# A change to a kernel

A Trainium2 kernel in raw Bass. Each change is traced through the code before it is run; then its result is given, and at the end why.

## The inputs

From the reference program:

~~~python
D_MODEL = 1024
BATCH = 1
SEQ = 256
DEPTH = 2
HEAD_DIM = 64
N_HEADS = D_MODEL // HEAD_DIM
N_HEADS_A = N_HEADS // 4
N_HEADS_B = N_HEADS // 4
N_HEADS_C = N_HEADS - N_HEADS_A - N_HEADS_B
WIDTH_A = N_HEADS_A * HEAD_DIM
WIDTH_B = N_HEADS_B * HEAD_DIM
WIDTH_C = N_HEADS_C * HEAD_DIM
DIFF_DIM = HEAD_DIM // 2
ROPE_THETA = 500000.0
ROPE_FRACTION = 4
Q_BLOCK = 128
MOBA_BLOCK = 256
MOBA_TOPK = 3
MOBA_Q_CHUNK = 32
DILATED_PATTERNS = ((128, 1), (512, 4), (2048, 16))
SW_BLOCK = 128
D_FF = ((8 * D_MODEL // 3 + 255) // 256) * 256
CONV_WIDTH = 3
EPS = 1e-6
NEG_INF = -1e30
DEPTH_2 = 1
SSM_WIDTH = D_MODEL // 2
SSM_GROUP = 16
SSM_GROUPS = SSM_WIDTH // SSM_GROUP
SSM_STATE = 64
DT_MIN = 1e-3
DT_MAX = 1e-1
ATTN_HEADS = 8
ATTN_KV_HEADS = 2
ATTN_WIDTH = ATTN_HEADS * HEAD_DIM
IDX_HEADS = 8
IDX_DIM = 32
TOPK_MAX = 256
ROPE_THETA_2 = 10000.0
NEG_BIG = -1e30
PEER_HEADS = 8
PEER_KEYS = 128
PEER_EXPERTS = PEER_KEYS * PEER_KEYS
PEER_KEY_DIM = 128
PEER_TOPK = 16
def setup_inputs(seed=0):
    out = dict(first_inputs(seed))
    for name, value in second_inputs(seed + 1).items():
        if name != "x":
            out[name + "_2"] = value
    return out
def setup_inputs(seed=0):
    import zlib
    import numpy as np
    out = dict(_drawn_inputs(seed))
    spreads = {}
    factors = {'a_re_2': 200.0,
     'norm_f_g_2': 22.961,
     'a_im_2': 32.4,
     'log_dt_2': 34.992,
     'b_re_2': 35.432,
     'b_im_2': 35.992,
     'c_re_2': 38.952,
     'c_im_2': 38.976}
    for name, (base, spread) in spreads.items():
        noise = np.random.default_rng([zlib.crc32(name.encode()), seed]).standard_normal(out[name].shape)
        drawn = base * np.exp(spread * noise) if base else spread * noise
        out[name] = __import__('jax').numpy.asarray(drawn.astype(out[name].dtype))
    for name, factor in factors.items():
        out[name] = (out[name] * factor).astype(out[name].dtype)
    return out
~~~

## The kernel

This version passes the check below. Parts that the changes do not touch are left out, as marked.

~~~python
import math
from contextlib import ExitStack
import numpy as np
import concourse.bass as bass
from concourse import mybir
F32 = mybir.dt.float32
F32R = mybir.dt.float32r
I32 = mybir.dt.int32
U32 = mybir.dt.uint32
BF16 = mybir.dt.bfloat16
ALU = mybir.AluOpType
ACTF = mybir.ActivationFunctionType
# ... lines 13 to 38 left out
    def up(self, *events):
        self.n += self.step
        for ev in events:
            self.values[ev] = self.n
        return self.sem
# ... lines 44 to 46 left out
    def wait_ge(self, signal, *events):
        if not events:
            value = signal.n
        elif self.counting:
            value = 0
        else:
            value = max(signal.values[ev] for ev in events)
        if value > self.met.get(signal.name, 0):
            self.met[signal.name] = value
            self.e.wait_ge(signal.sem, value)
class Count:
    def then_inc(self, sem, n):
        return self
# ... lines 60 to 65 left out
def tcols(t):
    return slice(t * 128, (t + 1) * 128)
ALLC = slice(0, 256)
def program(nc, x_d, pos_d, consts_d, smalls_d, win_d, wout_d, wup_d, wdown_d, rows_d, wu_d, wqkv_d, wqk_d, wga_d, wsm_d,
            wglu_d, wsu_d, wau_d, wout2_d, wpq_d, keys_d, ut_d, vt_d, out_d, spill_d):
    with ExitStack() as ctx:
        def scoped(where, name, n, dt=F32):
            return where.enter_context(nc.sbuf_tensor(name, [128, n], dt))
        xs = scoped(ctx, "xs", 2048)
# ... lines 75 to 111 left out
        H_s = scoped(ctx, "H", 32768)
        sc_oh = ExitStack()
        oh_s = scoped(sc_oh, "oh", 1024)
# ... lines 115 to 117 left out
        banks = [ctx.enter_context(nc.psum_tensor(f"bank{i}", [128, 512], F32)) for i in range(8)]
        def signal(name, step=1):
            return Signal(ctx.enter_context(nc.semaphore(name)), name, step)
        pe_out, act_out, dve_out, pool_out = [signal(n) for n in ("pe_out", "act_out", "dve_out", "pool_out")]
# ... lines 122 to 127 left out
        plan, first = [], {}
# ... lines 129 to 143 left out
        stage("wqkv", quarters(wqkv_d[0]) + quarters(wqkv_d[1]))
        stage("wqk", [(wqk_d, 320, True)])
        stage("wga", sum([quarters(wga_d[n]) for n in range(4)], []))
        stage("wglu", [(wglu_d[n], 1024, True) for n in range(2)])
        stage("wsu", quarters(wsu_d[0]) + quarters(wsu_d[1]))
        stage("wau", quarters(wau_d[0]) + quarters(wau_d[1]))
        stage("wout2", quarters(wout2_d[0]) + quarters(wout2_d[1]))
        stage(("row", "f", 2), [(rows_d[6], 1024, False)])
        stage("wpq", [(wpq_d[n], 1024, True) for n in range(16)])
        stage("keys", [(keys_d[:, h * 1024:h * 1024 + 1024], 1024, False) for h in range(2)])
        n_early = len(plan)
        stage("ut", [(ut_d[n], 1024, True) for n in range(128)])
        stage("vt", [(vt_d[n], 1024, True) for n in range(128)])
        stage(("row", "o"), [(rows_d[7], 1024, False)])
        n_units = len(plan)
        slot = [i % 6 if i < n_early else (i - n_early) % 4 for i in range(n_units)]
        held, halves_of, before, halved = [], [], {}, {}
        for i in range(n_units):
            held.append(before.get(slot[i]))
            halves_of.append(halved.get(slot[i]))
            before[slot[i]] = i
            if plan[i][2]:
                halved[slot[i]] = i
        until, a = [], 0
        for i in range(n_units):
# ... lines 169 to 176 stand in the diff
            if first["ut"] <= i < first["ut"] + J_GATE:
                lower.append("p")
            elif first["ut"] <= i < first["vt"]:
                lower.append("d")
            elif i >= first["ut"]:
                lower.append("dp"[i % 2])
            elif i >= first["wpq"]:
                lower.append("dp"[i % 2])
            elif i >= first["wglu"] - 2:
                lower.append("p")
            elif d2:
                lower.append("d")
            else:
                L = 0 if i < first["row", "n", 1] else 1
                if first["row", "n", L] + 7 <= i < first["wdown", L] - 5 and not (L == 0 and i < first["win", 0] + 6):
                    lower.append("ddp"[i % 3])
                elif first["wdown", L] <= i < first["wdown", L] + 14:
                    lower.append("p")
                elif first["wdown", L] + 14 <= i < first["wdown", L] + NTILE:
                    lower.append("d")
                else:
                    lower.append("dp"[i % 2])
        def raw_of(i):
            return raws[slot[i]][:, 0:plan[i][1]]
        def high_of(i):
# ... lines 202 to 210 left out
        x = xs[:, :].rearrange("p (t d) -> p t d", t=2)
# ... lines 212 to 234 left out
        iob = stat(64).bitcast(BF16)
# ... lines 236 to 302 left out
            for h in range(8):
                o = 64 * (h % 2)
                maps2.append((t + 1, qT2[o:o + 64, h // 2, tcols(t)], qT2[o:o + 64, 4 + h // 4, 0:128 * t + 128],
                              [proj[:, k, 640 + 64 * (h // 4):704 + 64 * (h // 4)] for k in range(2)],
                              mask2[t][:, 0:128 * t + 128], 0.125, 4 + t, 64 * h, t))
        H = H_s[:, :].rearrange("p (j t) -> p j t", j=128)
        R_AT = 16800
        assert R_AT >= K_W - 128 + S_W + 8192 + 6144
        r_at = [R_AT]
        def RT(n):
            r_at[0] += n
            assert r_at[0] <= 32768
            return H_s[:, r_at[0] - n:r_at[0]]
        pqT = RT(4096).rearrange("p (n t) -> p n t", n=16)
        S = RT(4096).rearrange("p (t n c) -> p t n c", t=2, n=16)
        v16 = RT(256).rearrange("p (n k) -> p n k", n=16)
        i16 = RT(256).bitcast(U32).rearrange("p (n k) -> p n k", n=16)
        if16 = RT(256).rearrange("p (n k) -> p n k", n=16)
        tops = RT(128).rearrange("p (h k) -> p h k", h=8)
        pos = RT(128).bitcast(U32).rearrange("p (h k) -> p h k", h=8)
        pa, pb = RT(128), RT(128)
        pau, pbu = RT(128).bitcast(U32), RT(128).bitcast(U32)
        gt = RT(128).rearrange("p (h k) -> p h k", h=8)
        zs = RT(8)
        sel = RT(256).rearrange("p (a n) -> p a n", a=2)
        cand = RT(2048).rearrange("p (h c) -> p h c", h=8)
# ... lines 329 to 337 stand in the diff
            return (0, 1, 4, 5)[j % 4]
        def gated_before(j):
            return min(max(j - J_GATE, 0), N_GR)
        bank_of = {}
        def ps(*item):
            return banks[bank_of[item]][:, :]
        def quad(bank, n=4):
            return bank[:, 0:n * 128].rearrange("p (k c) -> p k c", k=n)
        down_order = [(f, t) for f in range(NTILE - 4) for t in range(2)]
        down_order += [(f, t) for t in range(2) for f in range(NTILE - 4, NTILE)]
        att_steps = [[] for _ in range(24)]
        c = 0
        for k in range(8, 24):
            for _ in range(1 + k % 2):
                att_steps[k].append(c)
                c += 1
        N_ATT = len(maps1)
        def sp(q):
            for i in range(n_units):
                j = held[i]
                if j is not None and plan[j][2]:
                    q.wait_ge(lo_out(j), ("lo", j))
                elif j is not None:
                    q.wait_ge(used_by(j), ("used", j))
                q.e.dma_start(raw_of(i), plan[i][0]).then_inc(slot_in[slot[i]].up(("raw", i)), 16)
            for t in range(2):
                q.wait_ge(dve_out, ("fin", t))
# ... lines 365 to 371 stand in the diff
                return list(of)[turn[0] % len(of)]
# ... lines 373 to 381 stand in the diff
                return m
            def mm3(out, lhs, rhs, start, stop, ready=None):
                n = len(lhs)
                for i in range(n):
                    if ready:
                        ready(i)
                    for j, (a, b) in enumerate(((0, 0), (0, 1), (1, 0))):
                        m = p.e.matmul(out, lhs[i][a], rhs[i][b], start=start and i == 0 and j == 0, stop=stop and i == n - 1 and j == 2)
                return m
            def unit(i):
                if plan[i][2]:
                    p.wait_ge(lo_out(i), ("lo", i))
                else:
                    p.wait_ge(slot_in[slot[i]], ("raw", i))
            def turned(st, src, ncol, ts, after, of=range(8)):
                for t in ts:
                    for q in range(ncol // 4):
                        b = rot(of)
                        claim(b)
                        p.wait_ge(*after(t))
                        for k in range(4):
                            m = p.e.transpose(banks[b][:, k * 128:k * 128 + 128], src[:, t, (4 * q + k) * 128:(4 * q + k + 1) * 128], ids[:, :])
                        m.then_inc(pe_out.up(("T", st, t, q)), 1)
                        bank_of["T", st, t, q] = b
                        emptied[b] = (dve_out, ("hT", st, t, q))
            def by_tokens(tag, u0, n_slabs, cw, nu, kper, off, ready, empties, of=range(8), skew=(), between=None):
                for n in range(n_slabs):
# ... lines 409 to 412 left out
                    for h, t in order:
# ... lines 414 to 420 left out
                        m = mm3(banks[b][:, 0:cw], [hT(off + h * kper + k, tcols(t)) for k in range(kper)],
                                [unit_pair(i, k, kper, slice(0, cw)) for k in range(kper)], h == 0, h == nu - 1,
                                lambda k: ready(t, h * kper + k))
                        if h == nu - 1:
                            bank_of[tag, n, t] = b
                            emptied[b] = empties(n, t)
                            m.then_inc(pe_out.up(("mm", tag, n, t), ("used", i) if t else None), 1)
# ... lines 428 to 431 left out
            def by_features(tag, u0, n_slabs, kt, c2, off, ready, empties):
                for n in range(n_slabs):
                    i = u0 + n
                    unit(i)
                    for c in range(c2):
                        b = rot()
                        claim(b)
                        m = mm3(banks[b][:, 0:256], [unit_pair(i, k, kt, tcols(c)) for k in range(kt)],
                                [hT(off + k, ALLC) for k in range(kt)], True, True, ready)
                        bank_of[tag, c2 * n + c] = b
                        emptied[b] = empties(c2 * n + c)
                        m.then_inc(pe_out.up(("mm", tag, c2 * n + c), ("used", i) if c == c2 - 1 else None), 1)
# ... lines 444 to 450 left out
            def scores(tag, maps, i, ready):
# ... lines 452 to 455 left out
                mm(banks[b][:, 0:128 * nk], [(qT, kT)]).then_inc(pe_out.up(("sc", tag, i)), 1)
                emptied[b] = (dve_out, ("msk", tag, i))
            def weights_turned(tag, maps, buf, i):
# ... lines 459 to 461 left out
                for k in range(maps[i][0]):
                    m = p.e.transpose(banks[b][:, 128 * k:128 * k + 128], buf[:, 1024 + 256 * (i % NB) + 128 * k:1152 + 256 * (i % NB) + 128 * k], ids[:, :])
                m.then_inc(pe_out.up(("eT", tag, i)), 1)
                emptied[b] = (act_out if i % 2 else dve_out, ("eTc", tag, i))
            def weighted(tag, maps, buf, i):
# ... lines 467 to 470 left out
                mm(banks[ob][:, oc:oc + 64], [(buf[:, 2048 + 256 * (i % NB) + 128 * k:2176 + 256 * (i % NB) + 128 * k], v[k]) for k in range(nk)]
# ... lines 472 to 474 left out
            for L in range(DEPTH):
# ... lines 476 to 481 left out
                def qk_turned(js, roped):
                    for j in js:
# ... lines 484 to 486 left out
                        for s in range(2):
                            for t in range(2):
                                m = p.e.transpose(banks[b][:, s * 256 + t * 128:s * 256 + t * 128 + 128], qkv[:, t, qk_cols[j + s]:qk_cols[j + s] + 128], ids[:, :])
                        m.then_inc(pe_out.up(("qkT", L, j)), 1)
                        bank_of["qkT", L, j] = b
                        emptied[b] = (act_out if j // 2 % 2 else dve_out, ("qkT", L, j))
                def att_step(c):
# ... lines 494 to 499 left out
                    for i, tag in ((15, "A"), (23, "B"), (31, "C"), (39, "C")):
                        if c - 4 == i:
                            emptied[maps1[i][6]] = (dve_out, ("mix", L, tag, maps1[i][0] - 1, "ps"))
                    if c - 4 == 7:
                        emptied[maps1[7][6]] = (dve_out, ("mix", L, "A", 0, "ps"))
# ... lines 505 to 510 left out
                for k in range(24):
                    next(slabs)
# ... lines 513 to 527 left out
                for f in range(NTILE):
                    b = rot()
                    claim(b)
                    for half in range(2):
                        i = first["wup", L] + 2 * f + half
                        unit(i)
                        m = mm3(banks[b][:, 256 * half:256 * half + 256], [unit_pair(i, k, 8, tcols(0)) for k in range(8)],
# ... lines 535 to 537 left out
                    emptied[b] = (dve_out, ("conv", L, f, 1))
                acc = [[rot() for _ in range(2)] for _ in range(2)]
                for f, t in down_order:
# ... lines 541 to 543 left out
                    for n in range(2):
# ... lines 545 to 548 left out
                        m = mm3(banks[b][:, :], [(yTh[:, f, tcols(t)], yTl[:, f, tcols(t)])], [unit_pair(i, 0, 1, slice(n * 512, (n + 1) * 512))],
                                f == 0, f == NTILE - 1)
                        if f == NTILE - 1:
                            bank_of["down", L, t, n] = b
                            emptied[b] = (dve_out, ("xd", L, t, n))
# ... lines 554 to 560 left out
            for j in range(2):
# ... lines 562 to 564 left out
                for i in range(4):
                    m = p.e.transpose(banks[b][:, i * 128:(i + 1) * 128], Br[j][:, 4 * i:4 * i + 4, :].rearrange("p n c -> p (n c)"), ids[:, :])
                m.then_inc(pe_out.up(("BT", j)), 1)
                bank_of["BT", j] = b
                emptied[b] = (act_out if j else dve_out, ("BT", j))
# ... lines 570 to 575 left out
            def state_in(n):
# ... lines 577 to 581 left out
                for j in range(2):
                    m = mm(banks[b][:, 256 * j:256 * j + 256], [(BT[o:o + 32, j, n // 4, :], uT[o:o + 32, n // 4, :])])
                m.then_inc(pe_out.up(("bu", n)), 1)
                bank_of["bu", n] = b
                emptied[b] = (dve_out, ("prod", n))
            def state_out(n):
# ... lines 588 to 593 left out
                for j, l in enumerate((Cr, nCi)):
                    m = p.e.matmul(banks[yb][o:o + 32, 0:256], l[:, 32 * n:32 * n + 32], states[n % 2][:, j, :], start=j == 0, stop=j == 1, tile_position=(0, o))
                m.then_inc(pe_out.up(("ys", n)), 1)
                bank_of["ys", n // 4] = yb
                emptied[yb] = (dve_out, ("gy", n // 4))
            state_in(0)
            for n in range(16):
# ... lines 601 to 604 left out
                next(fill)
            state_out(15)
            for _ in range(4):
                next(fill)
            for j in (8, 6, 0, 2, 4):
# ... lines 610 to 613 left out
                for s in range(ns):
                    for t in range(2):
                        m = p.e.transpose(banks[b][:, s * 256 + t * 128:s * 256 + t * 128 + 128], srcs2[j + s][:, t, :], ids[:, :])
                m.then_inc(pe_out.up(("qT2", j)), 1)
                bank_of["qT2", j] = b
                emptied[b] = (act_out, ("qT2", j))
            def chosen(t):
                for h in range(8):
# ... lines 622 to 625 left out
                    mm(banks[b][:, 0:128 * t + 128], [(qT2[o:o + 32, 6 + h // 4, tcols(t)], qT2[o:o + 32, 8, 0:128 * t + 128])]
                       ).then_inc(pe_out.up(("idx", t, h)), 1)
                    bank_of["idx", t, h] = b
                    emptied[b] = (act_out, ("rel", t, h))
# ... lines 630 to 643 left out
            for t in range(2):
                emptied[4 + t] = (dve_out, ("ya", t))
# ... lines 646 to 652 left out
            for t in range(2):
                for n in range(0, 16, 4):
                    b = rot()
                    claim(b)
                    p.wait_ge(dve_out, ("ev", "pq", n + 2))
                    p.wait_ge(act_out, ("ev", "pq", n + 3))
                    unit(u + n // 8)
                    for j in range(4):
                        m = mm(banks[b][:, j * 128:(j + 1) * 128],
                               [(pqT[:, n + j, tcols(t)], raw_of(u + n // 8)[:, (n + j) % 8 * 128:(n + j) % 8 * 128 + 128])])
                    m.then_inc(pe_out.up(("S", t, n), *([("used", u), ("used", u + 1)] if t and n == 12 else [])), 1)
                    bank_of["S", t, n] = b
                    emptied[b] = (act_out if n // 4 % 2 else dve_out, ("S", t, n))
            def hidden(j):
                i, b = first["ut"] + j, hid_bank(j)
                unit(i)
                claim(b)
                m = mm3(banks[b][:, 0:256], [unit_pair(i, k, 8, tcols(0)) for k in range(8)], [hT(k, ALLC) for k in range(8)], True, True, ready_both(("f", 2)))
                m.then_inc(pe_out.up(("used", i), ("hid", j)), 1)
                emptied[b] = (dve_out, ("HG", j)) if gated_before(j) else (act_out, ("H", j))
            def sel_turned(t):
                b = 2 + t
                claim(b)
                p.wait_ge(dve_out, ("picked", t))
                for j, src in enumerate((gt.rearrange("p h k -> p (h k)"), sel[:, 0, :], sel[:, 1, :])):
                    m = p.e.transpose(banks[b][:, j * 128:(j + 1) * 128], src, ids[:, :])
                m.then_inc(pe_out.up(("sel", t)), 1)
                emptied[b] = (dve_out, ("selG", t))
# ... lines 681 to 693 stand in the diff
                        i = first["vt"] + j
                        if t == 0:
                            unit(i)
                            p.wait_ge(dve_out, ("acl", j))
                        for n in range(2):
                            b = 4 + 2 * t + n
                            if j == 0:
                                claim(b)
                            m = mm3(banks[b][:, :], [(ach[j % 2][:, tcols(t)], acl[j % 2][:, tcols(t)])], [unit_pair(i, 0, 1, slice(n * 512, (n + 1) * 512))],
                                    j == 0, j == 127)
                            if t and n:
                                m.then_inc(pe_out.up(("used", i), ("V", j), ("Vend", t) if j == 127 else None), 1)
                            elif n and j == 127:
                                m.then_inc(pe_out.up(("Vend", t)), 1)
            for j in range(128):
                if j in J_SEL:
                    sel_turned(J_SEL.index(j))
                hidden(j)
                if 0 <= j - J_GATE < N_GR:
                    gates_of(j - J_GATE)
            for j in range(126):
                down([j])
            down([126, 127])
        def act(a):
            for out, src, sig, ev in ((x, x_d, x_in, "x"), (pos_i, pos_d, pos_in, "pos"), (ids[:, :], consts_d[:, 0:128], id_in, "id"),
                                      (con_s[:, :], consts_d[:, 128:K_W], con_in, "con"), (sml(0, S_W), smalls_d, sml_in, "sml")):
                a.e.dma_start(out, src).then_inc(sig.up(ev), 16)
            at = [0]
            def stream(i):
                while at[0] <= until[i]:
                    u = at[0]
                    at[0] += 1
                    if plan[u][2]:
                        a.wait_ge(slot_in[slot[u]], ("raw", u))
                        if halves_of[u] is not None:
                            a.wait_ge(pe_out, ("used", halves_of[u]))
                        a.e.activation(high_of(u), raw_of(u), ACTF.Copy).then_inc(act_hi.up(("hi", u)), 1)
# ... lines 731 to 747 left out
            def weights_copied(tag, maps, buf, i):
                nk = maps[i][0]
                if i % 2:
                    a.wait_ge(pe_out, ("eT", tag, i))
                    do(buf[:, 2048 + 256 * (i % NB):2048 + 256 * (i % NB) + 128 * nk], banks[2 + i % 2][:, 0:128 * nk], ACTF.Copy, ("eTc", tag, i))
# ... lines 753 to 766 left out
            for L in range(DEPTH):
                for k in range(24):
                    if k == 0 and L:
                        turned(("n", 1), (1,), 2)
                    if k % 4 == 3:
                        a.wait_ge(pe_out, ("mm", ("win", L), k // 4, 1))
# ... lines 773 to 818 left out
                        do(cb[f % 4][half], ps("up", L, f)[:, 256 * half:256 * half + 256], ACTF.Identity, ("c", L, f, half), scale=col[:, 2:3], bias=col[:, 3:4])
# ... lines 820 to 844 left out
            for c in range(4):
                if c % 2:
                    a.wait_ge(pe_out, ("mm", "u", c))
# ... lines 848 to 851 left out
            def projections():
                for n in range(2):
                    for h in range(4):
                        if h == 3:
                            for t in range(2):
                                a.wait_ge(pe_out, ("mm", "wqkv", n, t))
# ... lines 858 to 860 left out
                for t in range(2):
                    a.wait_ge(pe_out, ("mm", "wqk", 0, t))
# ... lines 863 to 865 left out
                for n in range(4):
                    for h in range(4):
                        if h == 3:
                            for t in range(2):
                                a.wait_ge(pe_out, ("mm", "wga", n, t))
# ... lines 871 to 874 left out
            for n in range(16):
                next(fill)
            a.wait_ge(dve_out, ("gy", 3))
            do(gy, gy, ACTF.Gelu_apprx_tanh, "gelu")
            for _ in range(4):
                next(fill)
# ... lines 881 to 895 left out
            for n in range(2):
                for c in (2 * n, 2 * n + 1):
                    a.wait_ge(pe_out, ("mm", "glu", c))
# ... lines 899 to 924 left out
            a.e.dma_start(spill_d, xs[:, :]).then_inc(spilled.up("spill"), 16)
            for c in range(16):
                if c % 2:
                    a.wait_ge(pe_out, ("mm", "pq", c))
# ... lines 929 to 933 left out
                    do(S[:, t, n:n + 4, :], quad(ps("S", t, n)), ACTF.Copy, ("S", t, n))
            stream(first["keys"])
            stream(first["keys"] + 1)
            for j in range(128):
                if j in J_SEL:
                    t = J_SEL.index(j)
                    a.wait_ge(dve_out, ("top", t))
                    do(gt, gt, ACTF.Exp, ("gt", t))
                stream(first["ut"] + j)
                n, b = 4 * gated_before(j), hid_bank(j)
                a.wait_ge(pe_out, ("hid", j))
                if j * 256 + 256 > R_AT:
                    a.wait_ge(dve_out, ("selG", 1))
                if n < 256:
                    do(H[:, j, n:256], banks[b][:, n:256], ACTF.Gelu_apprx_tanh, ("H", j))
                if n:
                    do(banks[b][:, 0:n], banks[b][:, 0:n], ACTF.Gelu_apprx_tanh, ("H", j))
                g = j - J_GATE
                if 0 <= g < N_GR:
                    a.wait_ge(pe_out, ("G", g))
                    do(H[:, j + 1:128, 4 * g:4 * g + 4], banks[gate_bank(g)][:, :].rearrange("p (t j) -> p j t", t=4)[:, j + 1:128, :],
                       ACTF.Copy, ("Gs", g))
            def split_gated(j):
                a.wait_ge(dve_out, ("G", N_GR - 1), ("HG", 127))
                if j >= 2:
                    a.wait_ge(pe_out, ("V", j - 2))
                do(ach[j % 2], H[:, j, :], ACTF.Copy, ("ach", j))
# ... lines 961 to 969 left out
            a.wait_ge(dve_out, ("G", N_GR - 1))
            a.e.dma_start(xs[:, :], spill_d).then_inc(back_in.up("back"), 16)
# ... lines 972 to 974 left out
        def dve(v):
            at = [0]
            def stream(i):
                while at[0] <= until[i]:
                    u = at[0]
                    at[0] += 1
                    if plan[u][2] and lower[u] == "d":
                        v.wait_ge(act_hi, ("hi", u))
                        v.e.tensor_tensor(low_of(u), raw_of(u), high_of(u).bitcast(F32), ALU.subtract).then_inc(dve_lo.up(("lo", u)), 1)
            def tt(out, a, b, op, ev=None, alone=False):
                if not alone:
                    v.wait_ge(dve_out)
                v.e.tensor_tensor(out, a, b, op).then_inc(dve_out.up(ev), 1)
# ... lines 988 to 996 left out
            def copy(out, a, ev=None, alone=False):
                if not alone:
                    v.wait_ge(dve_out)
                v.e.tensor_copy(out, a).then_inc(dve_out.up(ev), 1)
# ... lines 1001 to 1014 left out
            def halves_low(k0, n, cols, src, hi, ev):
                v.wait_ge(act_out, hi)
                tt(hTl[:, k0:k0 + n, cols], src, hTh[:, k0:k0 + n, cols].bitcast(F32), ALU.subtract, ev, alone=True)
# ... lines 1018 to 1032 left out
            def opening():
                v.wait_ge(pos_in, "pos")
                v.wait_ge(con_in, "con")
                copy(posf, pos_i)
                a3 = ang.rearrange("p (t f) -> p t f", t=2)
                tt(a3, posf.unsqueeze(2).broadcast_to([128, 2, 12]), con(K_INV, 12).unsqueeze(1).broadcast_to([128, 2, 12]), ALU.mult)
                reduced(ra, ang, rn, 0.0, "ra")
                reduced(rb, ang, rn, 0.25, "rb")
                copy(iot, iota[:, 0:16])
                copy(iob, iota)
# ... lines 1043 to 1053 left out
            def state_constants():
# ... lines 1055 to 1072 left out
                tt(t16[2], t16[1], xr, ALU.is_equal)
# ... lines 1074 to 1099 left out
            def phase_tables(L):
                ptmp = att[:, 0:512].rearrange("p (n t) -> p n t", n=2)
                tv = con(K_T, 256).unsqueeze(1).broadcast_to([128, 2, 256])
                v.wait_ge(pool_out, ("y", L, NTILE - 1))
                for n in range(8 * L, 8 * L + 8, 2):
                    fb = fr[:, n:n + 2].unsqueeze(2).broadcast_to([128, 2, 256])
# ... lines 1106 to 1113 left out
            def rope(u, half, cos, sin, tmp, ev):
                n = 2 * u.shape[2] * half
                per = tmp[0].shape[1] // n
                ts4 = [tmp[i // per][:, i % per * n:(i % per + 1) * n].rearrange("p (t u f) -> p t u f", t=2, u=u.shape[2]) for i in range(4)]
                x1, x2 = u[:, :, :, 0:half], u[:, :, :, half:2 * half]
                cb_ = cos.unsqueeze(2).broadcast_to([128, 2, u.shape[2], half])
                sb_ = sin.unsqueeze(2).broadcast_to([128, 2, u.shape[2], half])
                tt(ts4[0], x1, cb_, ALU.mult)
                tt(ts4[1], x2, sb_, ALU.mult, alone=True)
                tt(ts4[2], x2, cb_, ALU.mult, alone=True)
                tt(ts4[3], x1, sb_, ALU.mult, alone=True)
                tt(x1, ts4[0], ts4[1], ALU.subtract)
                tt(x2, ts4[2], ts4[3], ALU.add, ev)
            def masked(tag, maps, buf, i):
# ... lines 1128 to 1131 left out
                v.e.tensor_tensor_reduce(buf[:, 256 * (i % NB):256 * (i % NB) + 128 * nk], banks[b][:, 0:128 * nk], mask, -scale, 3e38, ALU.add, ALU.min,
                                         mx[:, i:i + 1]).then_inc(dve_out.up(("msk", tag, i)), 1)
            def weights_copied(tag, maps, buf, i):
                nk = maps[i][0]
                if i % 2 == 0:
                    v.wait_ge(pe_out, ("eT", tag, i))
                    copy(buf[:, 2048 + 256 * (i % NB):2048 + 256 * (i % NB) + 128 * nk], banks[2 + i % 2][:, 0:128 * nk], ("eTc", tag, i), alone=True)
            def add_to_x(n, t, bank, ev):
                tt(x[:, t, n * 512:(n + 1) * 512], x[:, t, n * 512:(n + 1) * 512], bank[:, :], ALU.add, ev, alone=True)
# ... lines 1141 to 1146 left out
            for L in range(DEPTH):
                spare = [mix[:, t, c:c + 256] for t in range(2) for c in (256, 512, 768)]
                def difference(t):
                    r, rl, bank = rden[:, 8 * t:8 * t + 8], rlam[t], banks[outs["A"][t]]
# ... lines 1151 to 1154 left out
                    oA = bank[:, :].rearrange("p (h c d) -> p h c d", h=4, c=2)
                    v.wait_ge(pe_out, ("pv", ("a", L), 8 * t + 7))
                    tt(ta, oA[:, :, 0, :], r[:, 0:8:2].unsqueeze(2).broadcast_to([128, 4, 64]), ALU.mult)
                    tt(tb, oA[:, :, 1, :], rl.unsqueeze(2).broadcast_to([128, 4, 64]), ALU.mult, ("mix", L, "A", t, "ps"))
# ... lines 1159 to 1165 left out
                    tt(ta, ta, gd[L].unsqueeze(1).broadcast_to([128, 4, 64]), ALU.mult)
                    v.wait_ge(pool_out, ("rs", "A", L, t))
                    tt(mix[:, t, 0:256].rearrange("p (h d) -> p h d", h=4), ta, rl.unsqueeze(2).broadcast_to([128, 4, 64]), ALU.mult)
                def normalised(i, n, t, c, tag, col, last):
# ... lines 1170 to 1173 left out
                    tt(mix[:, t, col:col + 64 * n].rearrange("p (h d) -> p h d", h=n),
                       banks[outs[tag][t]][:, c:c + 64 * n].rearrange("p (h d) -> p h d", h=n),
                       r.unsqueeze(2).broadcast_to([128, n, 64]), ALU.mult, ("mix", L, tag, t, "ps"))
                later = []
                def att_step(c):
# ... lines 1179 to 1185 left out
                    for g in later:
                        next(g, None)
# ... lines 1188 to 1194 left out
                for k in range(24):
                    if k == 0 and L:
                        v.wait_ge(pe_out, ("mm", ("win", L), 0, 0))
                        copy(qkv[:, 0, 0:512], ps(("win", L), 0, 0), ("ev", "win", L, 0, 0), alone=True)
                        turned(("n", 1), (1,), 2)
                    elif k == 0 or k % 4 == 3 and k > 3:
                        v.wait_ge(pe_out, ("mm", ("win", L), k // 4, 0))
                        copy(qkv[:, 0, k // 4 * 512:k // 4 * 512 + 512], ps(("win", L), k // 4, 0), ("ev", "win", L, k // 4, 0), alone=True)
                    stream(first["win", L] + k)
                    next(constants_, None)
# ... lines 1205 to 1207 left out
                    for j in {7: (0,), 16: (4,), 20: (8,), 22: (12,)}.get(k, ()):
                        v.wait_ge(pe_out, ("qkT", L, j))
                        copy(qkT[:, j:j + 2, :], ps("qkT", L, j)[:, :].rearrange("p (s t) -> p s t", s=2), ("qkT", L, j), alone=True)
# ... lines 1211 to 1218 left out
                for n in range(2):
                    for h in range(4):
                        if h in (0, 3):
                            t = h // 3
                            v.wait_ge(pe_out, ("mm", ("wout", L), n, t))
# ... lines 1224 to 1234 left out
                        bank = ps("up", L, f)[:, 256 * half:256 * half + 256]
# ... lines 1236 to 1263 left out
            krb = kr.unsqueeze(2).broadcast_to([128, 16, 32])
            kib = ki.unsqueeze(2).broadcast_to([128, 16, 32])
# ... lines 1266 to 1274 left out
            for c in range(4):
                if c % 2 == 0:
                    v.wait_ge(pe_out, ("mm", "u", c))
                    copy(uT[:, c, :], ps("u", c)[:, 0:256], ("ev", "u", c), alone=True)
                stream(first["wu"] + c)
            v.wait_ge(pe_out, ("BT", 0))
            copy(BT[:, 0], quad(ps("BT", 0)), ("BT", 0), alone=True)
# ... lines 1282 to 1290 left out
            for n in range(16):
                cs = tab_s[:, :].rearrange("p (a n t) -> p a n t", a=2, n=16)[:, :, n, :]
                csb = cs.unsqueeze(1).broadcast_to([128, 2, 2, 256])
# ... lines 1294 to 1296 left out
                tt(prod[0], bv.unsqueeze(2).broadcast_to([128, 2, 2, 256]), csb, ALU.mult, ("prod", n))
                v.wait_ge(dve_out)
                tt(w_in[:, 0, :], prod[0][:, 0, 0, :], prod[0][:, 1, 1, :], ALU.add, ("w", n, 0), alone=True)
                tt(w_in[:, 1, :], prod[0][:, 1, 0, :], prod[0][:, 0, 1, :], ALU.subtract, ("w", n, 1), alone=True)
                if n:
                    v.wait_ge(pool_out, ("prod", n - 1))
                for j in range(2):
                    v.wait_ge(dve_out, ("w", n, j))
                    v.e.tensor_tensor_scan(z[:, j, :], rr[:, n:n + 1].broadcast_to([128, 256]), w_in[:, j, :], 0.0, ALU.mult, ALU.add
# ... lines 1306 to 1316 left out
            for t in range(2):
                copy(ki4[:, t], proj[:, t, 1024:1056].unsqueeze(1).broadcast_to([128, 4, 32]))
            for t in range(2):
                kv = proj[:, t, 512:640].rearrange("p (h d) -> p h d", h=2)
                for r in range(2):
                    copy(kk2[:, t, :, r, :], kv, "dup")
            projections(4)
            def chosen(t):
                s_, m_ = sc[t][:, 0:128 * t + 128], mask2[t][:, 0:128 * t + 128]
                for h in range(8):
# ... lines 1327 to 1329 left out
                    if h == 0:
                        ts(s_, r, wcol, None, ALU.mult, None, ("rel", t, h))
                    else:
                        stt(s_, r, wcol, s_, ALU.mult, ALU.add, ("rel", t, h))
                stt(s_, s_, 0.0625, maskC[:, t, 0:128 * t + 128], ALU.mult, ALU.add)
                for r in range(8):
                    v.wait_ge(dve_out)
                    v.e.max(m8, s_).then_inc(dve_out.up(), 1)
                    v.wait_ge(dve_out)
                    v.e.match_replace(s_, m8, s_, TAKEN).then_inc(dve_out.up(), 1)
                ts(m_, s_, -2e38, NEG, ALU.is_gt, ALU.mult)
# ... lines 1341 to 1346 left out
            for n in range(2):
                for c in (2 * n, 2 * n + 1):
# ... lines 1349 to 1351 left out
                    halves_low(4 + c, 1, ALLC, tmp.unsqueeze(1), ("ysh", c), ("ysl", c))
                stream(first["wglu"] + n)
            chosen(1)
            def gated(tag, which):
                for n in range(2):
                    for h in range(2):
                        if h == 1:
                            for t in range(2):
                                sl = gates[:, t, which * 1024 + n * 512:which * 1024 + (n + 1) * 512]
                                v.wait_ge(pe_out, ("mm", tag, n, t))
# ... lines 1362 to 1367 left out
            for c in range(20):
# ... lines 1369 to 1372 left out
                if c - 4 in (7, 15):
# ... lines 1374 to 1378 left out
                    tt(ya[:, t, :].rearrange("p (h d) -> p h d", h=8), banks[4 + t][:, :].rearrange("p (h d) -> p h d", h=8),
                       r.unsqueeze(2).broadcast_to([128, 8, 64]), ALU.mult, ("ya", t))
# ... lines 1381 to 1383 left out
            for n in range(2):
                for h in range(4):
                    if h in (0, 3):
                        t = h // 3
                        v.wait_ge(pe_out, ("mm", "wout2", n, t))
# ... lines 1389 to 1394 left out
            for c in range(16):
                if c % 2 == 0:
                    v.wait_ge(pe_out, ("mm", "pq", c))
                    copy(pqT[:, c, :], ps("pq", c)[:, 0:256], ("ev", "pq", c), alone=True)
                stream(first["wpq"] + c)
            for t in range(2):
                for n in (0, 8):
                    v.wait_ge(pe_out, ("S", t, n))
                    copy(S[:, t, n:n + 4, :], quad(ps("S", t, n)), ("S", t, n), alone=True)
            stream(first["keys"])
            stream(first["keys"] + 1)
            def top16(values, index, s_, ev=None):
                v.wait_ge(dve_out)
                v.e.max(values[:, 0:8], s_).then_inc(dve_out.up(), 1)
                v.wait_ge(dve_out)
                v.e.max_index(index[:, 0:8], values[:, 0:8], s_).then_inc(dve_out.up(), 1)
                v.wait_ge(dve_out)
                v.e.match_replace(s_, values[:, 0:8], s_, TAKEN).then_inc(dve_out.up(), 1)
                v.wait_ge(dve_out)
                v.e.max(values[:, 8:16], s_).then_inc(dve_out.up(), 1)
                v.wait_ge(dve_out)
                v.e.max_index(index[:, 8:16], values[:, 8:16], s_).then_inc(dve_out.up(), 1)
            def routing(t):
# ... lines 1418 to 1422 left out
                tt(cand.rearrange("p h (i j) -> p h i j", i=16), vv[:, :, 0, :].unsqueeze(3).broadcast_to([128, 8, 16, 16]),
                   vv[:, :, 1, :].unsqueeze(2).broadcast_to([128, 8, 16, 16]), ALU.add)
                for h in range(8):
                    top16(tops[:, h, :], pos[:, h, :], cand[:, h, :])
                    yield
                tt(gt, tops, tops[:, :, 0:1].broadcast_to([128, 8, 16]), ALU.subtract, ("top", t))
                posf_ = pos.rearrange("p h k -> p (h k)")
                ts(pau, posf_, 4, None, ALU.logical_shift_right, None)
                ts(pbu, posf_, 15, None, ALU.bitwise_and, None)
                copy(pa, pau)
                copy(pb, pbu)
                copy(if16, i16)
                yield
                ifv = if16.rearrange("p (h c) k -> p h c k", c=2)
                for c, pp in ((0, pa), (1, pb)):
                    tt(oh, pp.rearrange("p (h k) -> p h k", h=8).unsqueeze(3).broadcast_to([128, 8, 16, 16]),
                       iot.unsqueeze(1).unsqueeze(1).broadcast_to([128, 8, 16, 16]), ALU.is_equal)
                    yield
                    tt(oh, oh, ifv[:, :, c, :].unsqueeze(2).broadcast_to([128, 8, 16, 16]), ALU.mult)
                    reduce_sum(sel[:, c, :].rearrange("p (h k) -> p h k", h=8), oh)
                    yield
                v.wait_ge(act_out, ("gt", t))
                reduce_sum(zs, gt)
                reciprocal(zs, zs)
                tt(gt, gt, zs.unsqueeze(2).broadcast_to([128, 8, 16]), ALU.mult, ("picked", t))
            def sel_turned(t):
                bank = banks[2 + t]
                v.wait_ge(pe_out, ("sel", t))
# ... lines 1451 to 1475 stand in the diff
                if n:
                    v.wait_ge(act_out, ("H", j))
                    tt(H[:, j, 0:n], H[:, j, 0:n], banks[hid_bank(j)][:, 0:n], ALU.mult, ("HG", j), alone=True)
            steps = routing(0)
            for j in range(128):
                if j in J_SEL:
                    for _ in steps:
                        pass
# ... lines 1484 to 1496 stand in the diff
                tt(acl[j % 2], H[:, j, :], ach[j % 2].bitcast(F32), ALU.subtract, ("acl", j), alone=True)
            split_gated(0)
            for j in range(128):
                if j + 1 < 128:
                    split_gated(j + 1)
                if j < 126:
                    stream(first["vt"] + j)
            stream(first["vt"] + 126)
            stream(first["vt"] + 127)
            for t in range(2):
                v.wait_ge(pe_out, ("Vend", t))
                v.wait_ge(back_in, "back")
                for n in range(2):
                    tt(x[:, t, n * 512:(n + 1) * 512], x[:, t, n * 512:(n + 1) * 512], banks[4 + 2 * t + n][:, :], ALU.add, ("xo", t))
                v.wait_ge(act_out, ("sq", "o", t))
                ts(ms[:, t:t + 1], ss[:, t:t + 1], 1.0 / 1024, EPS, ALU.mult, ALU.add, ("ms", "o", t))
                v.wait_ge(pool_out, ("rs", "o", t))
                v.wait_ge(slot_in[slot[first["row", "o"]]], ("raw", first["row", "o"]))
                stt(x[:, t, :], x[:, t, :], rstd[:, t:t + 1], raw_of(first["row", "o"]), ALU.mult, ALU.mult, ("fin", t))
        def pool(g):
            at = [0]
            def stream(i):
                while at[0] <= until[i]:
                    u = at[0]
                    at[0] += 1
                    if plan[u][2] and lower[u] == "p":
                        g.wait_ge(act_hi, ("hi", u))
                        g.e.tensor_tensor(low_of(u), raw_of(u), high_of(u).bitcast(F32), ALU.subtract).then_inc(pool_lo.up(("lo", u)), 1)
            def tt(out, a, b, op, ev=None, alone=False):
                if not alone:
                    g.wait_ge(pool_out)
                g.e.tensor_tensor(out, a, b, op).then_inc(pool_out.up(ev), 1)
# ... lines 1529 to 1531 left out
            def rope(u, half, cos, sin, tmp, ev):
                n = 2 * u.shape[2] * half
                per = tmp[0].shape[1] // n
                ts4 = [tmp[i // per][:, i % per * n:(i % per + 1) * n].rearrange("p (t u f) -> p t u f", t=2, u=u.shape[2]) for i in range(4)]
                x1, x2 = u[:, :, :, 0:half], u[:, :, :, half:2 * half]
                cb_ = cos.unsqueeze(2).broadcast_to([128, 2, u.shape[2], half])
                sb_ = sin.unsqueeze(2).broadcast_to([128, 2, u.shape[2], half])
                tt(ts4[0], x1, cb_, ALU.mult)
                tt(ts4[1], x2, sb_, ALU.mult)
                tt(ts4[2], x2, cb_, ALU.mult)
                tt(ts4[3], x1, sb_, ALU.mult)
                tt(x1, ts4[0], ts4[1], ALU.subtract)
                tt(x2, ts4[2], ts4[3], ALU.add, ev)
# ... lines 1545 to 1601 left out
            for n in range(16):
                cs = tab_s[:, :].rearrange("p (a n t) -> p a n t", a=2, n=16)[:, :, n, :]
                csb = cs.unsqueeze(1).broadcast_to([128, 2, 2, 256])
                g.wait_ge(dve_out, ("z", n))
                g.wait_ge(act_out, ("tab", 1), ("BT", 1))
                tt(prod[1], z.unsqueeze(2).broadcast_to([128, 2, 2, 256]), csb, ALU.mult, ("prod", n))
# ... lines 1608 to 1610 left out
                tt(states[n % 2][:, 1, :], prod[1][:, 0, 1, :], prod[1][:, 1, 0, :], ALU.add, ("state", n), alone=True)
# ... lines 1612 to 1633 left out
            for j in range(128):
                stream(first["ut"] + j)
# ... lines 1636 to 1641 left out
        for engine in (pe, sp, act, dve, pool):
# ... lines 1643 to 1690 left out
def layout(i):
# ... lines 1692 to 1711 left out
    up = np.asarray(i["w_up"]).reshape(DEPTH, 8, 128, 2, NTILE, 128)
    a["wup"] = up.transpose(0, 4, 3, 2, 1, 5).reshape(DEPTH, 2 * NTILE, 128, 1024)
    a["wdown"] = np.asarray(i["w_down"]).reshape(DEPTH, NTILE, 128, 1024)
    a["rows"] = np.stack([np.broadcast_to(np.asarray(g), (128, 1024)) for g in (
# ... lines 1716 to 1739 left out
    a["ut"] = u.transpose(1, 3, 2, 0).reshape(128, 128, 1024)
# ... lines 1741 to 1743 left out
_ORDER = ["x", "pos", "consts", "smalls", "win", "wout", "wup", "wdown", "rows", "wu", "wqkv", "wqk", "wga", "wsm", "wglu", "wsu",
          "wau", "wout2", "wpq", "keys", "ut", "vt"]
# ... lines 1746 to 1760 left out
~~~

## The check

Each version is built for the chip and then run in the instruction-level simulator with its race detector on. The run must end, and the outputs must be finite and agree with the reference within bounds. A version can fail by a data race, a semaphore race, a deadlock, NaN or inf, wrong values, a read of memory that it has not written, or a refusal by the build. The simulator fills memory that was never written with NaN and refuses most reads of bytes that still belong to an earlier tile. The race detector takes semaphore waits and drains, with what follows from them, as order. Queue order serves between TensorE's matmuls and transposes, except in the row-tile case below; on another engine it does not order a compute instruction's write after an earlier compute instruction's read, whatever the distance. It also counts as data races, when nothing orders them, two engines on one PSUM bank and 32-partition quadrant, reads included; two matmuls from different row tiles of one tiling mode into one bank and quadrant; and two Pool instructions in which different Q7 cores both read or both write the same 16 partitions, the cores being counted from each operand's start partition. A wait on an engine's compute instruction covers its earlier compute instructions. Most reads of SBUF or PSUM bytes last written under another tensor's name are refused, padding included.

## Change 1, to the kernel above

~~~diff
--- before.py
+++ after.py
@@ -169,8 +169,8 @@
             while a < n_units and (held[a] is None or held[a] < i):
                 a += 1
             until.append(a - 1)
-        J_SEL = (29, 58)
-        J_GATE, N_GR = 60, 64
+        J_SEL = (25, 51)
+        J_GATE, N_GR = 53, 64
         lower = []
         for i in range(n_units):
             d2 = first["wga"] - 8 <= i < first["wglu"] - 2
@@ -329,9 +329,9 @@
         oh = RT(2048).rearrange("p (h k j) -> p h k j", h=8, k=16)
         selG = xs[:, 0:384].bitcast(BF16).rearrange("p (s t) -> p s t", s=3)
         sel1, sel2 = [xs[:, 384 + 128 * j:512 + 128 * j].bitcast(BF16) for j in range(2)]
-        oneh = [xs[:, 640 + 256 * j:896 + 256 * j] for j in range(5)] + [oh_s[:, 256 * j:256 * j + 256] for j in range(4)]
-        oneh = [a.bitcast(BF16).rearrange("p (s n) -> p s n", s=4) for a in oneh]
-        N_OH = len(oneh)
+        iota4 = xs[:, 640:896].bitcast(BF16).rearrange("p (n t) -> p n t", t=4)
+        ohA = [a.bitcast(BF16).rearrange("p (n t) -> p n t", t=4) for a in (xs[:, 896:1152], oh_s[:, 768:1024])]
+        ohB = [a.bitcast(BF16).rearrange("p (s n t) -> p s n t", s=3, t=4) for a in (xs[:, 1152:1920], oh_s[:, 0:768])]
         def gate_bank(g):
             return (2, 3, 6, 7)[g % 4]
         def hid_bank(j):
@@ -365,7 +365,7 @@
                 q.e.dma_start(out_d[tcols(t), :], x[:, t, :]).then_inc(out_sent.up(("out", t)), 16)
             q.wait_ge(out_sent, ("out", 0), ("out", 1))
         def pe(p):
-            emptied, also = [None] * 8, [None] * 8
+            emptied = [None] * 8
             turn = [0]
             def rot(of=range(8)):
                 turn[0] += 1
@@ -373,9 +373,6 @@
             def claim(b):
                 if emptied[b]:
                     p.wait_ge(emptied[b][0], *emptied[b][1:])
-                if also[b]:
-                    p.wait_ge(also[b][0], *also[b][1:])
-                    also[b] = None
             def mm(out, pairs):
                 for i, (l, r) in enumerate(pairs):
                     m = p.e.matmul(out, l, r, start=i == 0, stop=i == len(pairs) - 1)
@@ -681,13 +678,11 @@
             def gates_of(g):
                 b = gate_bank(g)
                 claim(b)
+                p.wait_ge(dve_out, ("oh", g))
                 for t in range(4):
-                    k = 4 * g + t
-                    p.wait_ge(dve_out, ("oh", k))
-                    o = oneh[k % N_OH]
-                    mm(banks[b][:, t * 128:(t + 1) * 128], [(o[:, 0, :], o[:, 1 + s_, :]) for s_ in range(3)]
-                       ).then_inc(pe_out.up(("Gt", k), ("G", g) if t == 3 else None), 1)
-                emptied[b], also[b] = (dve_out, ("G", g)), (act_out, ("Gs", g))
+                    m = mm(banks[b][:, t * 128:(t + 1) * 128], [(ohA[g % 2][:, :, t], ohB[g % 2][:, s_, :, t]) for s_ in range(3)])
+                m.then_inc(pe_out.up(("G", g)), 1)
+                emptied[b] = (dve_out, ("G", g))
             def down(js):
                 for t in range(2):
                     for j in js:
@@ -1451,25 +1446,30 @@
                 v.wait_ge(spilled, "spill")
                 copy(sel1[:, tcols(t)], bank[:, 128:256])
                 copy(sel2[:, tcols(t)], bank[:, 256:384])
+                if t == 0:
+                    copy(iota4, iob.unsqueeze(2).broadcast_to([128, 128, 4]), "iota4")
                 for j in range(3):
                     copy(selG[:, j, tcols(t)], bank[:, 0:128], ("selG", t))
                     if j < 2:
                         tt(bank[:, 0:128], bank[:, 0:128], selG[:, j, tcols(t)], ALU.subtract)
             def one_hots(g):
-                for k in range(4 * g, 4 * g + 4):
-                    o = oneh[k % N_OH]
-                    v.wait_ge(dve_out, ("selG", 1))
-                    if k >= N_OH:
-                        v.wait_ge(pe_out, ("Gt", k - N_OH))
-                    v.e.tensor_scalar(o[:, 0, :], iob, sel1[:, k:k + 1], None, ALU.is_equal).then_inc(dve_out.up(), 1)
-                    for s_ in range(3):
-                        v.e.tensor_scalar(o[:, 1 + s_, :], iob, sel2[:, k:k + 1], selG[:, s_, k:k + 1], ALU.is_equal, ALU.mult
-                                          ).then_inc(dve_out.up(("oh", k)), 1)
+                ts4 = slice(4 * g, 4 * g + 4)
+                oA, oB = ohA[g % 2], ohB[g % 2]
+                def each(a):
+                    return a.unsqueeze(1).broadcast_to([128, 128, 4])
+                v.wait_ge(dve_out, ("selG", 1), "iota4")
+                if g >= 2:
+                    v.wait_ge(pe_out, ("G", g - 2))
+                tt(oA, iota4, each(sel1[:, ts4]), ALU.is_equal, alone=True)
+                tt(oB[:, 2], iota4, each(sel2[:, ts4]), ALU.is_equal, ("ohB", g), alone=True)
+                v.wait_ge(dve_out, ("ohB", g))
+                for s_ in range(3):
+                    tt(oB[:, s_], oB[:, 2], each(selG[:, s_, ts4]), ALU.mult, ("oh", g), alone=True)
             def gates_in(g):
                 n = J_GATE + g + 1
                 hv = H[:, 0:n, 4 * g:4 * g + 4]
                 v.wait_ge(pe_out, ("G", g))
-                v.wait_ge(act_out, ("H", J_GATE + g))
+                v.wait_ge(act_out, ("Gs", g))
                 tt(hv, hv, banks[gate_bank(g)][:, :].rearrange("p (t j) -> p j t", t=4)[:, 0:n, :], ALU.mult, ("G", g), alone=True)
             def gated_hidden(j):
                 n = 4 * gated_before(j)
@@ -1484,13 +1484,16 @@
                     sel_turned(J_SEL.index(j))
                     steps = routing(1) if j == J_SEL[0] else iter(())
                 next(steps, None)
-                stream(first["ut"] + j)
+                if j % 5 == 4:
+                    next(steps, None)
                 g = j - J_GATE
+                if 0 <= g < N_GR:
+                    one_hots(g)
+                stream(first["ut"] + j - (g >= 0))
                 if 0 < g <= N_GR:
                     gates_in(g - 1)
                 gated_hidden(j - 1)
-                if 0 <= g < N_GR:
-                    one_hots(g)
+            stream(first["ut"] + 127)
             gated_hidden(127)
             def split_gated(j):
                 v.wait_ge(act_out, ("ach", j))
~~~

### Trace

1. The diff, hunk by hunk.
 - `J_SEL` goes from (29, 58) to (25, 51) and `J_GATE` from 60 to 53; `N_GR` stays 64. This shifts `lower`, `gated_before`, and the loops on PE, ACT, DVE and Pool.
 - The nine `oneh` buffers become `iota4` (xs 640:896), two `ohA` (xs 896:1152, oh_s 768:1024) and two `ohB` (xs 1152:1920, oh_s 0:768), in bf16.
 - `also` leaves `pe` and `claim`.
 - `gates_of` has one wait per group, strided operands, one increment `("G", g)`, and no `Gs` in the claim.
 - `sel_turned` on DVE writes `iota4` at t == 0.
 - `one_hots` becomes five `tensor_tensor` instructions per group.
 - `gates_in` waits `("Gs", g)` instead of `("H", J_GATE + g)`.
 - The DVE loop takes an extra routing step when j % 5 == 4, puts `one_hots(g)` first, streams one unit later once g >= 0, and adds a trailing `stream`.

2. Indices. g runs 0 to 63 for j = 53 to 116. `gated_before(127)` = min(74, 64) = 64, so n = 256 there; at j = 53 it is 0. `if n < 256` on ACT then skips the H write only for j >= 117, as intended. At j = 117, g = 64 and `if 0 < g <= N_GR` runs `gates_in(63)`, the last one. The tail is complete.

3. Buffer sizes. `iota4` has 256 fp32 words = 512 bf16 = 128 x 4. `ohA` is the same. `ohB` has 768 words = 1536 bf16 = 3 x 128 x 4. In xs, `selG` ends at 384 and `sel1`, `sel2` at 640; the rest ends at 1920 of 2048. oh_s is used exactly to 1024. Nothing overlaps.

4. Is the overwritten memory free? xs is spilled by ACT, and `v.wait_ge(spilled, "spill")` stands before the copies. `copy(iota4, ...)` is not `alone`, so it also waits for every earlier DVE instruction. oh_s is `oh` in routing. Routing(1) is drained by `for _ in steps: pass` at j = 51, and `sel_turned(1)` issues `("selG", 1)` after that; `one_hots` waits for that event. `iob` was written in `opening`. The restore DMA waits for DVE `("G", 63)`, which follows PE's `("G", 63)`, hence the last matmul read. This closes.

5. Reuse across groups. For g = 2, `oA` is `ohA[0]`, read by group 0's matmuls. `v.wait_ge(pe_out, ("G", g - 2))` stands before the first write, and `("G", 0)` rides on the last of group 0's 12 matmuls; a wait on an engine's compute instruction covers its earlier compute instructions. Group 63 waits for `("G", 61)`. This closes against PE.

6. Order inside one `one_hots`, with g = 0. The instructions on DVE are:
 - D1: `tt(oA, iota4, each(sel1[:, ts4]), ALU.is_equal, alone=True)`.
 - D2: `tt(oB[:, 2], iota4, ..., ALU.is_equal, ("ohB", g), alone=True)`.
 - a wait on `("ohB", g)`.
 - D3, s_ = 0: writes `oB[:, 0]`, reads `oB[:, 2]`.
 - D4, s_ = 1: writes `oB[:, 1]`, reads `oB[:, 2]`.
 - D5, s_ = 2: writes `oB[:, 2]`, reads `oB[:, 2]`.
 The read-after-write from D2 to D3 is ordered by the wait. D5 reading and writing the same elements in one instruction is exact overlap, so that alone is not the question.
 The question is whether D5's write of `oB[:, 2]` is ordered after the reads by D3 and D4. All three have `alone=True`, and `tt` then skips `v.wait_ge(dve_out)`. No wait is between them: the loop body holds only the `tt`. The one preceding wait is for D2's value, which is below those of D3 and D4. D3 to D5 each increment `dve_out` under `("oh", g)`, but DVE does not wait on D3's or D4's increment before D5.
 Could queue order close it? The check states that on an engine other than TensorE queue order does not order a write after an earlier read, whatever the distance. The Trainium skill's VectorE page likewise calls the per-op DRAIN a start-to-start gap and not a data-visibility fence. So D4's read and D5's write of the same 1024 bytes per partition are unordered, and D3's read too.
 Elsewhere the printed DVE code waits in this situation: `rope` reads x1 in an `alone` step, then `tt(x1, ...)` is without `alone`. The same bytes are at stake for every g, from g = 0 (xs 1664:1920) and g = 1 (oh_s 512:768). Finding: a write-after-read data race on DVE, on every schedule.

7. Is the wait cache a rescue? `wait_ge` emits only if the value exceeds `met`; it can drop waits but not add any between D3 and D5. No.

8. PE side. `p.wait_ge(dve_out, ("oh", g))` takes the last value recorded, D5's, which covers D1 to D4. The operands `ohA[..][:, :, t]` step 4 elements along the free dimension with 128 columns; partitions still come from dim 0. Legal. Output is 128 columns per t, 512 in the bank.

9. PSUM banks. Without `also`, the next claim of bank 2 (g = 4) waits only for DVE `("G", 0)`. `gates_in(0)` itself now waits `("Gs", 0)`, so ACT's read precedes it, and no ACT and DVE reads meet in the bank. ACT issues `("Gs", g)` after `("H", 53 + g)`, so the replaced wait is still covered. This closes. `sel_turned` leaves banks 2 and 3 with `("selG", t)`, ahead of the gates.

10. Progress. At j = 55, DVE waits for `("G", 0)`, which PE issues at j = 53 after `hidden(53)` and `one_hots(0)`. The four slots in use make `until` reach three units beyond its argument, so `stream(j - 1)` still covers unit j + 2, beyond what `hidden(j)` needs. ACT's `hi` for unit j + 2 waits on `used` of j - 2, already behind. `gates_in(g - 1)` needs `("Gs", g - 1)`, made in ACT's trip j - 1. No cycle appears. Pool's part from `first["ut"]` shrinks with `J_GATE`, and DVE takes units from 53 up; both use the same `lower`. Lines of Pool's tail are left out.

11. Values. `is_equal` yields 0 or 1, and the product with a bf16 `selG` term is exact in bf16. H writes from j = 65 up wait for `("selG", 1)`, issued at j = 51. No numerical suspicion remains.

12. Forecast. The banks, buffer reuse and progress close. What does not close is step 6: the in-place s_ = 2 product overwrites the mask that the two preceding `alone` products read, with no wait between. It occurs in the first group and does not depend on timing in the detector's account. A data race is expected to be the first failure.

Verdict before the run: it fails with a data race (chance of passing: 4 in 100).

### Result

The version passed the check. It also gave the right result on a Trainium2 chip.

## Why change 1 passed

A near version failed with a data race:

~~~text
PsumBankConflict: PSUM bank conflict (core 0): DVE READ(bank2) and the earlier Activation READ(bank2) both use PSUM bank 2, partitions 0-31, and nothing orders them: the earlier instruction is Activation instruction #849 and engine DVE is only synchronized with Activation instructions through #848.
Prior Instruction I-2885 : ACT Activation wait:S[pe_out]>=758 out=[dt.float32@H_set+13824:[[32768, 128], [256, 74], [1, 4]]] in=[dt.float32@bank2_set+54:[[512, 128], [1, 74], [128, 4]], 0, 1, 0] func=ActivationFunctionType.Copy  update:S[act_out]++1
[cut]
~~~

From that version to this one:

~~~diff
--- before.py
+++ after.py
@@ -366,5 +366,5 @@
             q.wait_ge(out_sent, ("out", 0), ("out", 1))
         def pe(p):
-            emptied, also = [None] * 8, [None] * 8
+            emptied = [None] * 8
             turn = [0]
             def rot(of=range(8)):
@@ -374,7 +374,4 @@
                 if emptied[b]:
                     p.wait_ge(emptied[b][0], *emptied[b][1:])
-                if also[b]:
-                    p.wait_ge(also[b][0], *also[b][1:])
-                    also[b] = None
             def mm(out, pairs):
                 for i, (l, r) in enumerate(pairs):
@@ -686,5 +683,5 @@
                     m = mm(banks[b][:, t * 128:(t + 1) * 128], [(ohA[g % 2][:, :, t], ohB[g % 2][:, s_, :, t]) for s_ in range(3)])
                 m.then_inc(pe_out.up(("G", g)), 1)
-                emptied[b], also[b] = (dve_out, ("G", g)), (act_out, ("Gs", g))
+                emptied[b] = (dve_out, ("G", g))
             def down(js):
                 for t in range(2):
@@ -1473,5 +1470,5 @@
                 hv = H[:, 0:n, 4 * g:4 * g + 4]
                 v.wait_ge(pe_out, ("G", g))
-                v.wait_ge(act_out, ("H", J_GATE + g))
+                v.wait_ge(act_out, ("Gs", g))
                 tt(hv, hv, banks[gate_bank(g)][:, :].rearrange("p (t j) -> p j t", t=4)[:, 0:n, :], ALU.mult, ("G", g), alone=True)
             def gated_hidden(j):
~~~

The riskiest place is the shared read of the gate bank. ACT's `("Gs", g)` copy and DVE's `gates_in(g)` both read `gate_bank(g)`, and by the check two engines on one bank and quadrant conflict, reads included; the Trainium skill's PSUM page says the same of the chip. `v.wait_ge(act_out, ("Gs", g))` orders them.

The near version waited for `("H", J_GATE + g)`. ACT issues that just before `Gs`, matching the message: DVE synchronized through #848, while #849 reads bank2. Its `[256, 74]` is `j + 1:128` at j = 53, so g = 0.

In the kernel before the change, the same `H` wait stood, but `stream(first["ut"] + j)` ran ahead of `gates_in(g - 1)`. Its newest unit's `hi` is issued by ACT after `Gs` of trip j - 1, so it covered that read. The change streams `j - (g >= 0)`, which loses this cover.

With the new wait, DVE's `("G", g)` implies `Gs`, so PE may drop `also`.

The products over `oB[:, 2]` were accepted. Likely the in-place third product is not held against the two reads before it; on the chip, VectorE's queue is strict FIFO by the skill's TensorE page, and the result was right.

The trace in hindsight. Step 6 went wrong: "So D4's read and D5's write of the same 1024 bytes per partition are unordered". It applied the check's sentence on writes after earlier reads to an instruction that also reads exactly the bytes it writes, and claimed a race "on every schedule". No printed line waits between D3 and D5, so the count was right; the assumed verdict of the detector was not. Its skill citation was also weak: the DRAIN warning concerns read-after-write, not a later write after a read.

The printed check does not state the exemption, so the code alone points against the result. The near run is evidence after the fact: it got as far as ACT's `Gs` for g = 0, behind all five of group 0's instructions, and the printed message reports only the bank.

Step 9 closed the deciding risk correctly, but did not name the moved `stream` call as the lost protection.

Two smaller steps were false without changing the outcome. Step 4 said that oh_s is `oh` in routing, but the diff's context has `oh = RT(2048)`, which lies in `H_s`; oh_s is a separate tensor of 1024 columns that the old `oneh` buffers already used. Step 10 dated DVE's wait for PE's `("G", 0)` a trip late: `gates_in(0)` makes it at j = 54.

To carry over. When a stream call is moved or delayed past a PSUM read, check whether its wait was what ordered another engine's read of the same bank, and that an explicit wait replaces it. Rank a same-engine write-after-read by an instruction that reads the same bytes as uncertain, not certain.
